# A change to a kernel

A Trainium2 kernel in raw Bass. Each change is traced through the code before it is run; then its result is given, and at the end why.

## The inputs

From the reference program:

~~~python
D_MODEL = 1024
BATCH = 1
SEQ = 1024
DEPTH = 1
MEM_LEN = 256
EXPAND = 2
D_MIX = EXPAND * D_MODEL
GLA_HEADS = 4
GLA_HEAD_K = 128
GLA_HEAD_V = 256
GLA_KEY_WIDTH = GLA_HEADS * GLA_HEAD_K
GLA_VAL_WIDTH = GLA_HEADS * GLA_HEAD_V
GLA_LOWRANK = 16
GLA_GATE_TAU = 16.0
HGRN_HEADS = 4
HGRN_HEAD_DIM = 128
HGRN_WIDTH = HGRN_HEADS * HGRN_HEAD_DIM
LB_FLOOR = 1e-30
XATTN_HEADS = 4
XATTN_HEAD_DIM = 128
XATTN_WIDTH = XATTN_HEADS * XATTN_HEAD_DIM
SPLIT_SIZES = (GLA_KEY_WIDTH, GLA_KEY_WIDTH, GLA_VAL_WIDTH, GLA_LOWRANK,
               HGRN_WIDTH, HGRN_WIDTH, HGRN_WIDTH,
               XATTN_WIDTH,
               D_MIX)
D_IN_PROJ = 6160
CHUNK = 16
NORM_EPS = 1e-6
PLE_DIM = 256
CHUNK_2 = 128
A_GROUPS = 8
A_GROUP_DIM = D_MODEL // A_GROUPS
A_WIDTH = A_GROUPS * A_GROUP_DIM
B_HEADS = 8
B_QK_DIM = 64
B_V_DIM = 2 * B_QK_DIM
B_QK_WIDTH = B_HEADS * 2 * B_QK_DIM
B_WIDTH = B_HEADS * B_V_DIM
Q_BLOCK = 128
ROPE_THETA = 10000.0
LN_EPS = 1e-5
RMS_EPS = 1e-5
def setup_inputs(seed=0):
    out = dict(first_inputs(seed))
    for name, value in second_inputs(seed + 1).items():
        if name != "x":
            out[name + "_2"] = value
    return out
def setup_inputs(seed=0):
    import zlib
    import numpy as np
    out = dict(_drawn_inputs(seed))
    spreads = {}
    factors = {'gla_b_gate': 3.449,
     'a_ln_g_2': 35.718,
     'a_ln_b_2': 64.0,
     'a_b_s_2': 8.0,
     'b_lam_q1_2': 3.693,
     'b_lam_k1_2': 8.0,
     'b_lam_q2_2': 64.0,
     'b_lam_k2_2': 64.0,
     'b_subln_g_2': 8.0}
    for name, (base, spread) in spreads.items():
        noise = np.random.default_rng([zlib.crc32(name.encode()), seed]).standard_normal(out[name].shape)
        drawn = base * np.exp(spread * noise) if base else spread * noise
        out[name] = __import__('jax').numpy.asarray(drawn.astype(out[name].dtype))
    for name, factor in factors.items():
        out[name] = (out[name] * factor).astype(out[name].dtype)
    return out
~~~

## The kernel

This version passes the check below. Parts that the changes do not touch are left out, as marked.

~~~python
from contextlib import ExitStack
import concourse.bass as bass
import concourse.mybir as mybir
import numpy as np
F32 = mybir.dt.float32
F32R = mybir.dt.float32r
I32 = mybir.dt.int32
ACT = mybir.ActivationFunctionType
ALU = mybir.AluOpType
AX = mybir.AxisListType
P = 128
TOK = 1024
D = 1024
KT = D // P
NT = TOK // P
HALF = 512
CB = 256
# ... lines 18 to 26 left out
CH = HALF // P
# ... lines 28 to 30 left out
BLK = P // 2
# ... lines 32 to 43 left out
TOTAL_BLOCKS = (6 + 2 + 9 + 1 + 3) * D // CB
# ... lines 45 to 50 left out
def build(nc, I, out):
# ... lines 52 to 66 left out
    with ctx:
        def sb(name, shape, dt=F32, where=ctx):
            return where.enter_context(nc.sbuf_tensor(name, shape, dt))
        def sem(name):
            return ctx.enter_context(nc.semaphore(name))
        ident = sb("ident", [P, P])
# ... lines 73 to 79 stand in the diff
        at_lo = sb("at_lo", [P, KT, TOK], F32R)
        w_raw = sb("w_raw", [P, 2, KT, CB])
        w_hi = [sb(f"w_hi{b}", [P, KT, CB], F32R) for b in range(2)]
        w_lo = [sb(f"w_lo{b}", [P, KT, CB], F32R) for b in range(2)]
        stage = sb("stage", [P, SLOTS, HALF])
        with ExitStack() as own:
            t4_lo = sb("t4_lo", [P, QUARTER, HALF], F32R, own)
        fill = sb("fill", [P, 2, TOK])
        fill_pairs = [fill[:, n, :].rearrange("p (a n) -> p a n", n=HALF) for n in (0, 1)]
        stage_pairs = [stage[:, n:n + 2, :] for n in (0, 2)]
        with ExitStack() as own:
# ... lines 91 to 93 left out
            w_mem = sb("w_mem", [P, 2, KT, CB], F32, own)
# ... lines 95 to 106 left out
        with ExitStack() as own:
# ... lines 108 to 115 left out
            rgt = sb("rec_gate", [P, 2, 2, HALF], F32, own)
# ... lines 117 to 121 left out
            rmx = sb("rec_mx", [P, 2, HALF], F32, own)
            rpre = sb("rec_pre", [P, 3, 2, HALF], F32, own)
            rth = fill[:, 0, :].rearrange("p (v n) -> p v n", n=HALF)
            rM = fill[:, 1, 0:KINDS * BLK].rearrange("p (l n) -> p l n", n=BLK)
        with ExitStack() as own:
            X = sb("X", [P, NT, D], F32, own)
            with ExitStack() as part:
                bc = sb("bc", [P, 2, D], F32, part)
# ... lines 130 to 143 left out
            with ExitStack() as part:
                peg = sb("ple_gate", [P, 2, HALF], F32, part)
                mpb = sb("merge_b", [P, 2, HALF], F32, part)
        mga, mgb, pT = stage[:, 0:2], stage[:, 2:4], fill
        with ExitStack() as own:
            sv0 = sb("sm_v0", [P, 2, D], F32, own)
            sgb = sb("sm_gb", [P, 2, D], F32, own)
            sws = sb("sm_ws", [P, 8, P], F32, own)
            sbs = sb("sm_bs", [P, 8, P], F32, own)
# ... lines 153 to 159 stand in the diff
                xr = sb("quarter_raw", [P, 3, QUARTER, HALF], F32, part)
            wx_hi = [sb(f"wx_hi{b}", [P, 3, QUARTER * P], F32R, own) for b in range(2)]
            wx_lo = [sb(f"wx_lo{b}", [P, 3, QUARTER * P], F32R, own) for b in range(2)]
            t4_hi = sb("t4_hi", [P, QUARTER, HALF], F32R, own)
            t1_hi, t1_lo, t2_hi, t2_lo, t3_hi, t3_lo = [sb(f"t{n}_{part_}", [P, QUARTER, HALF], F32R, own)
                                                        for n in (1, 2, 3) for part_ in ("hi", "lo")]
            xs = sb("weight_sums", [P, 3, QUARTER * P], F32, own)
            xu = sb("partial", [P, 2, HALF], F32, own)
        with ExitStack() as own:
# ... lines 169 to 185 left out
            dpre = sb("da_pre", [P, 2, 2, HALF], F32, own)
# ... lines 187 to 189 left out
        def bank(n, count=1):
            return ctx.enter_context(nc.psum_tensor(f"bank{n}", [P, count, HALF], F32))
        ps_gemm = [bank(0)[:, 0, :], bank(1)[:, 0, :]]
# ... lines 193 to 201 left out
        def give_credits(eng, engine):
            for s, credit in credits.get(engine, []):
                eng.sem_inc(s, credit)
        w_loaded = [sem("w_loaded0"), sem("w_loaded1")]
        w_high = sem("w_high")
        w_split = credited("w_split", "pool", 2)
        tile_done = credited("tile_done", "pe", 8)
        tile_out = credited("tile_out", "act", 2)
# ... lines 210 to 217 left out
        FILLED3 = FILLED2 + 2 * KT + 4
        dve_steps = [0]
        def link(dve, ins):
            dve_steps[0] += 1
            ins.then_inc(step, 1)
            dve.wait_ge(step, dve_steps[0])
        def phase_end(eng, n):
            eng.drain().then_inc(phase, 1)
            eng.wait_ge(phase, 5 * n)
        def phase_left(pe):
            pe.drain().then_inc(phase, 1)
        def root(pool, to, of, eps, sem_, between):
            shape = list(of.shape)
            pool.tensor_tensor(to, of, cols[:, eps:eps + 1].broadcast_to(shape), ALU.add).then_inc(sem_, 1)
            pool.wait_ge(sem_, between)
            pool.tensor_tensor(to, to, cols[:, ROOT:ROOT + 1].broadcast_to(shape), ALU.pow).then_inc(sem_, 1)
        class Segment:
            g, u = 0, 0
            def __init__(self, n, form, func, dest, at, scale=1.0, step=CB):
                self.n, self.form, self.func, self.dest, self.at, self.scale, self.step = n, form, func, dest, at, scale, step
# ... lines 238 to 241 left out
            def place(self, g, u, stride, it0):
                self.first, self.stride = g, stride
                self.g0, self.u0, self.at0 = g - it0 * stride, u - it0 * stride, self.at - it0 * 2 * CB
        def alternate(segs, it0):
            g, u = segs[0].first, segs[0].u0
            for n, s in enumerate(segs):
# ... lines 248 to 257 left out
        gemm_rec = [
            Segment(2, "F", ACT.Copy, feat1, GATE + 2 * CB),
            Segment(2, "F", ACT.Copy, feat1, HQ, step=GATE + 4 * CB - HQ),
            Segment(2, "T", ACT.Copy, tok1, 4 * CB),
            Segment(2, "F", ACT.Copy, feat1, HQ + CB, step=GATE + 4 * CB - HQ),
            Segment(2, "F", ACT.Copy, feat1, XQ),
            Segment(2, "F", ACT.Copy, feat1, GATE + 6 * CB),
        ]
        gemm_out = [[Segment(4, "T", None, None, 0)], [Segment(2, "T", None, None, c) for c in (0, 2 * CB)]]
# ... lines 267 to 272 left out
        gemm_before = [Segment(2, "F", ACT.Silu, feat2, ZB + 2 * CB)]
        def load_pair(sp, pair):
            for b in range(2):
                row = pair * (2 * P) + b * P
                sp.wait_ge(w_split, pair * 2 + (b + 1))
                sp.dma_start(w_raw[:, b, :, :].rearrange("p k n -> p (k n)"),
                             I["weights"][bass.ds(row if isinstance(pair, int) else sp.snap(row), P), :]
                             ).then_inc(w_loaded[b], 16)
        def load_block(sp, g):
            sp.wait_ge(w_split, g + 1)
# ... lines 283 to 287 left out
        def split_low(pool, it, b):
            pool.wait_ge(w_high, it * 2 + (b + 1))
            pool.tensor_tensor(w_lo[b][:], w_raw[:, b, :, :], w_hi[b][:].bitcast(F32),
                               ALU.subtract).then_inc(w_split, 1)
        def low_of(pool, segs):
            with pool.Fori(segs[0].first // 2 + 1, min((segs[-1].first + segs[-1].n) // 2 + 1, TOTAL_BLOCKS // 2)) as it:
                for b in range(2):
                    split_low(pool, it, b)
        def split_high(act, s, it, b):
            act.wait_ge(tile_done, it * (4 * s.stride) + (4 * (s.g0 + b) + 12))
            act.wait_ge(w_loaded[b], it * (8 * s.stride) + (s.g0 // 2 + 2) * 16)
            nc.scalar.activation(w_hi[b][:], w_raw[:, b, :, :], ACT.Copy).then_inc(w_high, 1)
        PARTS = 4
        def gemm_part(pe, s, it, b, i, part, filled=None):
            if part == 0:
                if i == 0:
                    pe.wait_ge(w_split, it * s.stride + (s.g0 + b + 3))
                pe.wait_ge(tile_out, it * (4 * s.stride) + (4 * (s.g0 + b) + i + 1))
# ... lines 306 to 308 left out
            if s.form == "F":
                f, h = i // 2, i % 2
                for k in range(part * KT // PARTS, (part + 1) * KT // PARTS):
                    wh, wl = [x[b][:, k, f * P:(f + 1) * P] for x in (w_hi, w_lo)]
                    ah, al = [x[:, k, h * HALF:(h + 1) * HALF] for x in (at_hi, at_lo)]
# ... lines 314 to 317 left out
            else:
                for n in range(part * 2 * KT // PARTS, (part + 1) * 2 * KT // PARTS):
# ... lines 320 to 322 left out
                    wh, wl = [x[b][:, k, :] for x in (w_hi, w_lo)]
                    ah, al = [x[:, k, t * P:(t + 1) * P] for x in (at_hi, at_lo)]
# ... lines 325 to 328 left out
            if part == PARTS - 1:
                last.then_inc(tile_done, 1)
        def whole_tile(pe, s, it, b, i, filled=None):
            for part in range(PARTS):
                gemm_part(pe, s, it, b, i, part, filled)
        def gemm_pe(pe, segs, filled=None):
            for s in segs:
                with pe.Fori(0, s.n // 2) as it:
                    for b in range(2):
                        for i in range(4):
                            for part in range(PARTS):
                                gemm_part(pe, s, it, b, i, part, filled if s is segs[0] and b == 0 else None)
        def evacuate(act, s, it, b, i):
            t = 4 * (s.g0 + b) + i
            act.wait_ge(tile_done, it * (4 * s.stride) + (t + 9))
            act.wait_ge(stored[i], it * (16 * s.stride) + (s.u0 + b + 1) * 16)
            nc.scalar.activation(stage[:, i, :], ps_gemm[i % 2], s.func, scale=s.scale).then_inc(tile_out, 1)
# ... lines 346 to 353 left out
            act.wait_ge(tile_out, it * (4 * s.stride) + (t + 3))
            act.dma_start(to, of).then_inc(stored[i], 16)
        def gemm_act(act, segs):
            for s in segs:
                with act.Fori(0, s.n // 2) as it:
                    for b in range(2):
                        if s.func is not None:
                            for i in range(4):
                                evacuate(act, s, it, b, i)
                        if s is not gemm_last[-1]:
                            split_high(act, s, it, b)
        class Beside:
# ... lines 366 to 369 left out
            def products(self, pe, it, slot, filled=None):
                for n in range(self.cuts[slot], self.cuts[slot + 1]):
                    pair, b, i, part = n // (8 * PARTS), n // (4 * PARTS) % 2, n // PARTS % 4, n % PARTS
# ... lines 373 to 434 left out
        gemm_last = [Segment(2, "T", None, None, c) for c in (0, 2 * CB)]
        assert Segment.g == TOTAL_BLOCKS
        def sum_tile(dve, s, it, b, i):
            dve.wait_ge(tile_done, it * 8 + (4 * (s.g0 + b) + i + 9))
            x = X[:, 2 * i:2 * i + 2, bass.ds(it * (2 * CB) + (s.at0 + b * CB), CB)]
            nc.vector.tensor_tensor(x, ps_gemm[i % 2].rearrange("p (t n) -> p t n", t=2), x, ALU.add).then_inc(tile_out, 1)
# ... lines 441 to 446 left out
        def all_stored(eng, segs):
            for n in range(SLOTS):
                eng.wait_ge(stored[n], 16 * (segs[-1].u_end + 1))
        def all_products(eng, segs):
            eng.wait_ge(tile_done, 4 * (segs[-1].first + segs[-1].n) + 8)
        def first_products(eng, segs):
            eng.wait_ge(tile_done, 4 * (segs[-1].first + segs[-1].n) + 7)
# ... lines 454 to 477 left out
        def p0_act(act):
            junk = stage[:].rearrange("p (a b) n -> p a (b n)", a=2)
            for t in range(MT + NT):
# ... lines 481 to 483 left out
                nc.scalar.activation(junk[:, t % 2], mem_in[:, t, :] if t < MT else x0[:, t - MT, :], ACT.Square,
                                     scale=D ** -0.5, accum_out=small[:, t:t + 1]).then_inc(ss_done, 1)
            act.wait_ge(consts_in, 48)
            for k in range(KT):
                act.wait_ge(mem_tp, k + 1)
                nc.scalar.activation(mem_t[:, k, :], ps_fill[k % 4][:, 0:MEM], ACT.Copy,
                                     scale=cols[:, MEMN + k:MEMN + k + 1]).then_inc(mem_ev, 1)
            for b in range(2):
                act.wait_ge(w_loaded[b], 16)
                nc.scalar.activation(w_hi[b][:], w_raw[:, b, :, :], ACT.Copy).then_inc(w_high, 1)
            for n in range(2 * KT):
                act.wait_ge(fill_tp, n + 1)
                nc.scalar.activation(at_hi[:, n % KT, n // KT * HALF:(n // KT + 1) * HALF], ps_fill[n % 4], ACT.Copy,
                                     scale=cols[:, NORM + n % KT:NORM + n % KT + 1]).then_inc(fill_hi, 1)
        def p0_dve(dve):
# ... lines 499 to 503 left out
            for n in range(2 * KT):
                k, h = n % KT, n // KT
                dve.wait_ge(fill_hi, n + 1)
                nc.vector.scalar_tensor_tensor(
                    at_lo[:, k, h * HALF:(h + 1) * HALF], ps_fill[n % 4], cols[:, NORM + k:NORM + k + 1],
                    at_hi[:, k, h * HALF:(h + 1) * HALF].bitcast(F32), ALU.mult, ALU.subtract).then_inc(fill_lo, 1)
# ... lines 510 to 541 left out
        def fill_transposes(pe, x, n0, ready, before, halves_=range(2)):
            for n in range(halves_[0] * KT, (halves_[-1] + 1) * KT):
                k, h = n % KT, n // KT
                if k == 0:
                    pe.wait_ge(ready, before + CH * (h + 1))
# ... lines 547 to 552 left out
        def p0_pool(pool):
# ... lines 554 to 557 left out
            for b in range(2):
                pool.wait_ge(w_high, b + 1)
                pool.tensor_tensor(w_lo[b][:], w_raw[:, b, :, :], w_hi[b][:].bitcast(F32),
                                   ALU.subtract).then_inc(w_split, 1)
# ... lines 562 to 580 left out
        def p1_pe(pe):
            gemm_pe(pe, gemm1[:1], lambda k, h: h * KT + k)
            pe.wait_ge(gl_low, 1)
            for h in range(2):
                for k in range(KT):
                    ah, al = [x[:, k, h * HALF:(h + 1) * HALF] for x in (at_hi, at_lo)]
# ... lines 587 to 604 left out
        def p1_act(act):
# ... lines 606 to 613 left out
            nc.scalar.activation(lbc[:, 5, :], lbc[:, 2, :], ACT.Ln, bias=1.0, scale=-1.0).then_inc(lb_act, 1)
            gemm_act(act, gemm1[:1])
            for h in range(2):
                act.wait_ge(gl_prod, h + 1)
                nc.scalar.activation(glrT[:, h * HALF:(h + 1) * HALF], ps_b[0:16, h, :], ACT.Copy).then_inc(gl_out, 1)
# ... lines 619 to 651 left out
        def gate_inputs(act, pair):
            for h in (2 * pair, 2 * pair + 1):
# ... lines 654 to 656 left out
                nc.scalar.activation(lz[:, h % 2, :], (ps_a, ps_b)[h % 2][:].rearrange("p a n -> p (a n)"),
                                     ACT.Identity, bias=cols[:, GLAB + h:GLAB + h + 1]).then_inc(z_in, 1)
        def gate_logs(act, pair, part):
            d = 4 * pair
            for h in range(2):
# ... lines 662 to 664 left out
                elif part == 1:
                    act.wait_ge(g_act, d + h + 1)
                    nc.scalar.activation(le[h][:], le[h][:], ACT.Ln, bias=1.0).then_inc(g_act, 1)
# ... lines 668 to 671 left out
        def forget_logs(act, head, part):
# ... lines 673 to 677 left out
            elif part == 1:
                act.wait_ge(g_act, a + 1)
                nc.scalar.activation(e, e, ACT.Ln, bias=1.0).then_inc(g_act, 1)
            elif part == 2:
# ... lines 682 to 685 left out
                nc.scalar.activation(e, e, ACT.Ln, bias=1.0).then_inc(g_act, 1)
# ... lines 687 to 690 left out
        def p1_dve(dve):
            nc.vector.tensor_scalar(norm_half[:], cols[:, GLAN:GLAN + 4], 0.5, None, ALU.mult)
            dve.wait_ge(gl_high, 1)
            nc.vector.tensor_tensor(gl_lo[:], gl_raw[:], gl_hi[:].bitcast(F32), ALU.subtract).then_inc(gl_low, 1)
            hl = cols[:, HLB:HLB + HEADS]
            nc.vector.tensor_tensor(lbc[:, 0, :], hl, hl, ALU.subtract).then_inc(lb_dve, 1)
# ... lines 697 to 705 left out
            for n in range(2):
# ... lines 707 to 712 left out
                for h in range(2):
# ... lines 714 to 716 left out
                    nc.vector.scalar_tensor_tensor(lg[h][:], lz[:, h, :], 0.0, le[h][:], ALU.min,
                                                   ALU.subtract).then_inc(g_dve, 1)
            first_dve(dve)
            dve.wait_ge(gl_ld, 48)
            with dve.Fori(0, HEADS) as it:
# ... lines 722 to 727 left out
                nc.vector.scalar_tensor_tensor(t, z, 0.0, e, ALU.min, ALU.subtract).then_inc(g_dve, 1)
                dve.wait_ge(g_dve, it * 8 + (d + 2))
                dve.wait_ge(k_st, it * 16 + 16)
                nc.vector.tensor_tensor(k, t, z, ALU.subtract).then_inc(g_dve, 1)
                dve.wait_ge(g_dve, it * 8 + (d + 3))
                nc.vector.tensor_scalar(z, t, diff, None, ALU.add).then_inc(g_dve, 1)
# ... lines 734 to 740 left out
                nc.vector.scalar_tensor_tensor(g, z, floor, e, ALU.add, ALU.add).then_inc(g_dve, 1)
# ... lines 742 to 1024 left out
        def gated(dve, head, mixer, c):
# ... lines 1026 to 1029 left out
            tok = slice(c % CH * P, (c % CH + 1) * P)
# ... lines 1031 to 1080 left out
        def normed(act, head, mixer, c):
# ... lines 1082 to 1084 left out
            nc.scalar.activation(ron[:, c % 2, 0:w], r_banks[c % 2][:, 0:w], ACT.Copy,
                                 scale=small[:, 8 + c:9 + c]).then_inc(r_on, 1)
# ... lines 1087 to 1093 left out
        def head_pe_rec(pe, head, mixer, after):
            w = mixer.nv * P
            for c in range(NT):
                u, tok = c // 2, slice(c % 2 * P, (c % 2 + 1) * P)
# ... lines 1098 to 1128 left out
        def rec_products(pe, head, c):
            u, tok = c // 2, slice(c % 2 * P, (c % 2 + 1) * P)
# ... lines 1131 to 1163 left out
        XSCALE = P ** -0.5
        PAIRS = HEADS // 2
# ... lines 1166 to 1255 left out
        def p3_act(act):
            all_products(act, gemm_rec)
            fill_high(act, mix_slots, 0, range(4, 5))
            for it in range(PAIRS):
                for j, hf, n in halves():
                    first, last = it == 0 and n == 0, it == PAIRS - 1 and n == 3
# ... lines 1262 to 1266 left out
                    for b in range(CH):
                        nc.scalar.activation(cp[:, b, :], ps_a[:, b // 2, (b % 2) * MEM:(b % 2 + 1) * MEM], ACT.Exp,
                                             bias=small[:, 4 + b:5 + b], scale=XSCALE,
# ... lines 1270 to 1288 left out
                    for b in range(CH):
                        nc.scalar.activation(cjunk[:, b, :], ps_6[:, b * P:(b + 1) * P], ACT.Square,
                                             scale=small[:, 16 + b:17 + b], accum_out=small[:, 20 + b:21 + b]).then_inc(c_ss, 1)
# ... lines 1292 to 1309 left out
        def p3_dve(dve):
            for it in range(PAIRS):
                for j, hf, n in halves():
                    first, last = it == 0 and n == 0, it == PAIRS - 1 and n == 3
# ... lines 1314 to 1352 left out
                    tok = slice(hf * HALF, (hf + 1) * HALF)
# ... lines 1354 to 1412 left out
        def last_sum(dve, s, n):
            dve.wait_ge(tile_done, 4 * s.first + n + 9)
            c = slice(s.at + n // 4 * CB, s.at + (n // 4 + 1) * CB)
            x = X[:, 2 * (n % 4):2 * (n % 4) + 2, c]
            nc.vector.tensor_tensor(x, ps_gemm[n % 2].rearrange("p (t n) -> p t n", t=2), x, ALU.add).then_inc(tile_out, 1)
# ... lines 1418 to 1582 left out
        def high_before(act, n):
# ... lines 1584 to 1586 left out
            nc.scalar.activation(w_hi[n][:], w_raw[:, n, :, :], ACT.Copy).then_inc(w_high, 1)
        def quarter_sums(dve, m):
# ... lines 1589 to 1593 left out
            nc.vector.tensor_tensor(u, odd, u, ALU.add).then_inc(q_dve, 1)
# ... lines 1595 to 1597 left out
            nc.vector.tensor_tensor(stage[:, 3, :], odd, u, ALU.add).then_inc(q_dve, 1)
            dve.wait_ge(q_done, PRODUCTS * m + 5)
            dve.wait_ge(q_dve, 5 * m + 4)
            nc.vector.tensor_tensor(stage[:, 3, :], even, stage[:, 3, :], ALU.add).then_inc(q_dve, 1)
# ... lines 1602 to 1605 left out
            nc.vector.tensor_tensor(stage[:, 2, :], odd, u, ALU.add).then_inc(q_dve, 1)
# ... lines 1607 to 1611 left out
            else:
                last.then_inc(tile_out, 4 * Q_N)
        def quarter_of(dve, to, kh, h):
            return nc.vector.tensor_tensor(to, quarter(at_hi, kh, h).bitcast(F32), quarter(at_lo, kh, h).bitcast(F32), ALU.add)
        def quarter_differences(dve):
# ... lines 1617 to 1620 left out
            nc.vector.tensor_tensor(b, a, b, ALU.subtract).then_inc(fill_tp, 1)
            link(dve, quarter_of(dve, c, 1, 1))
            nc.vector.tensor_tensor(a, c, a, ALU.subtract).then_inc(fill_tp, 1)
            dve.wait_ge(fill_tp, 4 * KT + 2)
            nc.vector.tensor_tensor(c, c, b, ALU.subtract).then_inc(fill_tp, 1)
            dve.wait_ge(fill_tp, 4 * KT + 3)
            for n, (raw, hi, lo) in enumerate(((b, t1_hi, t1_lo), (a, t3_hi, t3_lo), (c, t2_hi, t2_lo))):
                dve.wait_ge(fill_hi, FILLED2 + 2 * KT + n + 1)
                nc.vector.tensor_tensor(lo[:], raw, hi[:].bitcast(F32), ALU.subtract).then_inc(fill_lo, 1)
            dve.wait_ge(fill_lo, FILLED3 - 1)
            link(dve, quarter_of(dve, b, 1, 0))
            nc.vector.tensor_tensor(b, b, c, ALU.subtract).then_inc(fill_tp, 1)
            dve.wait_ge(fill_tp, 4 * KT + 4)
            dve.wait_ge(fill_hi, FILLED3)
            nc.vector.tensor_tensor(t4_lo[:], b, t4_hi[:].bitcast(F32), ALU.subtract).then_inc(fill_lo, 1)
# ... lines 1636 to 1671 left out
        DSCALE = DK ** -0.5
# ... lines 1673 to 1678 left out
        def p5_sp(sp):
            for segs in (gemm2, gemm_quarters):
                gemm_sp(sp, segs)
            sp.wait_ge(tile_done, ALL_QUARTERS + 8)
# ... lines 1683 to 1689 left out
        def p8_sp(sp):
# ... lines 1691 to 1706 left out
            sp.wait_ge(fill_lo, FILLED3 + 8)
# ... lines 1708 to 1722 left out
        def outputs_high(act, h, ks):
            for k in ks:
# ... lines 1725 to 1728 left out
                nc.scalar.activation(at_hi[:, k, half(h)], output_slice(k, h), ACT.Copy).then_inc(fill_hi, 1)
        def outputs_low(dve, h, ks):
            for k in ks:
                dve.wait_ge(fill_hi, FILLED3 + h * KT + k + 1)
                nc.vector.tensor_tensor(at_lo[:, k, half(h)], output_slice(k, h), at_hi[:, k, half(h)].bitcast(F32),
                                        ALU.subtract).then_inc(fill_lo, 1)
        def row_of(eng, n):
            return n * P if isinstance(n, int) else eng.snap(n * P)
        def queries_load(sp, head):
# ... lines 1738 to 1743 left out
            for x, swapped, at, done in ((dqx[head % 2], dqs, QF + row, d_in), (dkx[head % 2], dks, KF + row, d_in)):
                sp.dma_start(x[:], feat2[at:at + P, :]).then_inc(done, 16)
                for n in range(4):
                    other = at + (n ^ 1) * 32
                    sp.dma_start(swapped[n * 32:(n + 1) * 32, :], feat2[other:other + 32, :]).then_inc(done, 16)
# ... lines 1749 to 1755 left out
        def rope_third(eng, x, swapped, ready, done, head, third):
            to = x[head % 2]
            if third == 0:
                eng.wait_ge(ready, 160 * (head + 1))
                eng.tensor_tensor(to[:], to[:], dcos[:], ALU.mult).then_inc(done, 1)
            elif third == 1:
                eng.tensor_tensor(swapped[:], swapped[:], dsin[:], ALU.mult).then_inc(done, 1)
            else:
                eng.wait_ge(done, 3 * head + 2)
                eng.tensor_tensor(to[:], to[:], swapped[:], ALU.add).then_inc(done, 1)
# ... lines 1766 to 1794 left out
        def p5_dve(dve):
# ... lines 1796 to 1817 left out
            nc.vector.tensor_reduce(dlam[:, 0:2], dlv[:, 0:4:2, :], AX.X, ALU.add).then_inc(d_tab, 1)
# ... lines 1819 to 1826 left out
        def head_dve(dve, it, last_head):
            scores_max(dve, it, 0)
            for qb in range(NT):
# ... lines 1830 to 1838 left out
                nc.vector.scalar_tensor_tensor(da[:, 0:n], dp[:, 0, 0:n], small[:, 8:9], dp[:, 1, 0:n], ALU.mult,
                                               ALU.add).then_inc(d_a, 1)
# ... lines 1841 to 1866 left out
        def outputs_gate(dve, it, qb):
            dve.wait_ge(d_F, it * 8 + (qb + 3))
            tok = slice(qb * P, (qb + 1) * P)
            nc.vector.scalar_tensor_tensor(dy[:, tok], ps_6[:, 0:P], dlam[:, 6:7], dg[it % 2][:, tok], ALU.mult,
                                           ALU.mult).then_inc(d_y, 1)
        def scores_max(dve, it, qb):
            for m, ps in enumerate((ps_a, ps_b)):
# ... lines 1874 to 1877 left out
                nc.vector.tensor_tensor(diag, diag, causal[:], ALU.add).then_inc(d_x, 1)
                dve.wait_ge(d_x, x + 1)
                nc.vector.reduce_max(small[:, m:m + 1], flat, AX.X).then_inc(d_x, 1)
                dve.wait_ge(d_x, x + 2)
                nc.vector.tensor_scalar(small[:, 2 + m:3 + m], small[:, m:m + 1], -DSCALE, None, ALU.mult).then_inc(d_nm, 1)
        def p5_act(act):
            s = gemm2[0]
            for n in range(s.n):
# ... lines 1886 to 1895 left out
                if n == 2:
                    act.wait_ge(fill_lo, FILLED3)
# ... lines 1898 to 1918 left out
        def values_load(eng, head):
            row = head * P
            eng.dma_start(dv[head % 2][:], tok2[:, VH + row:VH + row + P].rearrange("(t p) n -> p t n", p=P)).then_inc(d_in_v, 16)
            eng.dma_start(dg[head % 2][:], feat2[ZB + row:ZB + row + P, :]).then_inc(d_in_g, 16)
# ... lines 1923 to 1960 left out
        def attention_exp(act, it, qb):
            act.wait_ge(d_a, it * 8 + (qb + 1))
            for m, ps in enumerate((ps_a, ps_b)):
                act.wait_ge(d_nm, it * 16 + (2 * qb + m + 1))
                n = (qb + 1) * P
                nc.scalar.activation(dp[:, m, 0:n], scored(ps, qb), ACT.Exp,
                                     bias=small[:, 2 + m:3 + m], scale=DSCALE,
# ... lines 1968 to 2092 left out
        def mixing_gelu(act, it, p):
            pair = branch[:, :, it * (4 * P) + p * (2 * P):it * (4 * P) + (p + 1) * (2 * P)]
            act.wait_ge(s_in_u[p], it * 16 + 16)
            nc.scalar.activation(pair, pair, ACT.Gelu).then_inc(s_f, 1)
# ... lines 2097 to 2131 left out
        def p7_dve(dve):
# ... lines 2133 to 2135 left out
            for h in range(2):
                branch_low(dve, FILLED3 + 2 * KT, h)
# ... lines 2138 to 2150 left out
        def mixing_weights(dve):
            dve.wait_ge(consts_in, 48 + 48 + 80)
            for g in range(8):
                last = nc.vector.tensor_tensor(sws[:, g, :], sws[:, g, :], swm, ALU.mult)
# ... lines 2155 to 2159 left out
        def branch_statistics(dve, it, p):
            done = it * 12 + 6 * p
            for c in range(2):
                v = sv[p][:, c, :]
                dve.wait_ge(s_f, it * 8 + VALUES[it][2 * p + c])
                if c == 1:
                    dve.wait_ge(s_st1, done + 1)
                for n in range(2):
                    last = nc.vector.bn_stats(sst[:, c, n, :], v[:, n * HALF:(n + 1) * HALF])
                last.then_inc(s_st1, 1)
        def branch_centre(dve, it, p):
            done = it * 12 + 6 * p
            for c in range(2):
                v = sv[p][:, c, :]
                mean_var = small[:, 32 + 4 * c:34 + 4 * c]
                dve.wait_ge(s_st1, done + 2)
                nc.vector.bn_aggr(mean_var, sst[:, c].rearrange("p a n -> p (a n)")).then_inc(s_st1, 1)
                dve.wait_ge(s_st1, done + 2 * c + 3)
                nc.vector.scalar_tensor_tensor(v, v, mean_var[:, 0:1], sgb[:, 0, :], ALU.subtract, ALU.mult).then_inc(s_st1, 1)
        def branch_scale(dve, it, p):
            done = it * 12 + 6 * p
            for c in range(2):
                v = sv[p][:, c, :]
                dve.wait_ge(s_st1, done + 2 * c + 4)
                dve.wait_ge(s_rs, it * 8 + (4 * p + 2 * c + 2))
                nc.vector.scalar_tensor_tensor(v, v, small[:, 34 + 4 * c:35 + 4 * c], sgb[:, 1, :], ALU.mult,
                                               ALU.add).then_inc(s_ws, 1)
        def branch_gate(dve, it, p):
            pair = branch[:, :, bass.ds(it * (4 * P) + p * (2 * P), 2 * P)]
            dve.wait_ge(s_f, it * 8 + GATES[it][p])
            nc.vector.tensor_tensor(pair, pair, sz[:], ALU.mult).then_inc(s_vn, 1)
        def branch_mixed(dve, it, j):
# ... lines 2192 to 2194 left out
            nc.vector.tensor_tensor(mix, (ps_a, ps_b)[j % 2][:].rearrange("p a (g n) -> p (a g) n", n=P), sbs[:], ALU.add).then_inc(s_vn, 1)
            dve.wait_ge(s_vn, it * 6 + MIXED[j])
            nc.vector.tensor_tensor(y, y, mix, ALU.mult).then_inc(s_y, 1)
        def branch_high(act, h):
            for k in range(KT):
                nc.scalar.activation(at_hi[:, k, half(h)], branch[:, k, half(h)], ACT.Copy).then_inc(fill_hi, 1)
        def branch_low(dve, before, h):
            for k in range(KT):
                dve.wait_ge(fill_hi, before + h * KT + k + 1)
                nc.vector.tensor_tensor(at_lo[:, k, half(h)], branch[:, k, half(h)], at_hi[:, k, half(h)].bitcast(F32),
                                        ALU.subtract).then_inc(fill_lo, 1)
        def p7_pe(pe):
            ready = lambda k, h: FILLED3 + h * KT + k
# ... lines 2208 to 2216 left out
                                                sv[j // 2][:, j % 2, g * P:(g + 1) * P], sws[:, g, :], start=True, stop=True)
                    last.then_inc(s_p, 1)
                beside_mixing.products(pe, it, 7, ready)
        m_in = [sem("m_in0"), sem("m_in1")]
        e_in = [sem("e_in0"), sem("e_in1")]
        m_gate, m_sum, e_gate, e_in_w, e_in_p = (sem(n) for n in ("m_gate", "m_sum", "e_gate", "e_in_w", "e_in_p"))
# ... lines 2223 to 2230 stand in the diff
            sp.dma_start(wple[:], I["w_ple"].rearrange("(k p) n -> p k n", p=P)).then_inc(e_in_w, 16)
        def p9_sp(sp):
            for it in range(2):
                for n in range(8):
                    row, tok = it * (4 * P) + n // 2 * P, half(n % 2)
                    sp.wait_ge(m_out, it * 8 + (n + 1))
                    for to, of in ((mga, feat2[GA:GA + D, tok]), (mgb, feat2[GB:GB + D, tok]), (mpb, prodB[:, tok])):
                        sp.dma_start(to[:, n % 2, :], of[row:row + P, :]).then_inc(m_in[n % 2], 16)
                    t = slice(n * P, (n + 1) * P)
                    sp.wait_ge(e_out, it * 8 + (n + 1))
                    sp.dma_start(peg[:, n % 2, :], tok2[t, PG:PG + D][:, half(it)]).then_inc(e_in[n % 2], 16)
                    sp.dma_start(X[:, n, half(it)], x2_dram[t, half(it)]).then_inc(e_in[n % 2], 16)
                    if n == 1:
                        load_pair(sp, it + (gemm_a[0].first // 2 + 1))
            sp.wait_ge(fill_lo, FILLED3 + 6 * KT)
            for n, of in enumerate(("ln_g", "ln_b")):
# ... lines 2247 to 2256 stand in the diff
            pe.wait_ge(s_y, NT + 2)
            s = gemm_a[0]
            with pe.Fori(0, 2) as it:
                for n in range(8):
                    for part in range(PARTS):
                        gemm_part(pe, s, it, n // 4, n % 4, part,
                                  (lambda k, h: FILLED3 + (2 + h) * KT + k) if n < 4 else None)
                    if n == 0:
                        pe.wait_ge(e_in_p, 16)
                        pe.wait_ge(e_in_w, 16)
                    pe.wait_ge(e_out, it * 8 + (n + 1))
                    for k in range(2):
                        last = nc.tensor.matmul(ps_fill[n % 2], pT[:, k, n * P:(n + 1) * P],
# ... lines 2270 to 2276 stand in the diff
                for n in range(8):
                    act.wait_ge(m_in[n % 2], it * 192 + 48 * (n // 2 + 1))
                    for x in (mga, mgb):
                        nc.scalar.activation(x[:, n % 2, :], x[:, n % 2, :], ACT.Sigmoid).then_inc(m_gate, 1)
                    act.wait_ge(e_in[n % 2], it * 128 + 32 * (n // 2 + 1))
                    nc.scalar.activation(peg[:, n % 2, :], peg[:, n % 2, :], ACT.Sigmoid).then_inc(e_gate, 1)
                    if n % 4 == 3 and (it, n) != (1, 7):
                        split_high(act, s, it, n // 4)
            first_products(act, gemm_a)
            act.wait_ge(m_out, 2 * KT + 1)
            branch_high(act, 0)
            all_products(act, gemm_a)
# ... lines 2289 to 2299 stand in the diff
                    if (it, n) == (1, 7):
                        branch_low(dve, FILLED3 + 4 * KT, 0)
                    merge(dve, it, n)
# ... lines 2303 to 2323 stand in the diff
            to = branch[:, it * 4 + n // 2, half(n % 2)]
            dve.wait_ge(m_gate, it * 16 + (2 * n + 2))
            nc.vector.tensor_tensor(b, b, p, ALU.mult).then_inc(m_sum, 1)
            dve.wait_ge(tile_done, it * 8 + (4 * s.g0 + n + 9))
            nc.vector.tensor_tensor(a, a, ps_gemm[n % 2], ALU.mult).then_inc(tile_out, 1)
            dve.wait_ge(m_sum, it * 16 + (2 * n + 1))
            dve.wait_ge(tile_out, it * 8 + (4 * s.g0 + n + 3))
            nc.vector.tensor_tensor(to, a, b, ALU.add).then_inc(m_out, 1)
            dve.wait_ge(e_gate, it * 8 + (n + 1))
            dve.wait_ge(e_prod, it * 8 + (n + 9))
            nc.vector.tensor_tensor(e, e, ps_fill[n % 2], ALU.mult).then_inc(m_sum, 1)
# ... lines 2335 to 2369 stand in the diff
            give_credits(sp, "sp")
            p0_sp(sp)
            phase_end(sp, 1)
            p1_sp(sp)
            phase_end(sp, 2)
            p2_sp(sp)
# ... lines 2376 to 2390 left out
        def _(pool):
# ... lines 2392 to 2394 left out
            low_of(pool, gemm1[:3])
            for b in range(2):
                split_low(pool, gemm1[3].first // 2 + 1, b)
            first_pool(pool)
            for b in range(2):
                split_low(pool, gemm1[3].first // 2 + 2, b)
            split_low(pool, REC_AT // 2, 0)
# ... lines 2402 to 2467 left out
def blocks(w, width=CB):
# ... lines 2469 to 2471 left out
def quarters(w, width=CB):
# ... lines 2473 to 2480 left out
def level_masks():
# ... lines 2482 to 2484 left out
    first = np.broadcast_to(np.arange(P)[:, None] < BLK, (P, BLK))
    return np.stack(masks + [i == j, first], 1).astype(np.float32).reshape(P, -1)
# ... lines 2487 to 2530 left out
    feed, I = {}, {}
# ... lines 2532 to 2534 left out
        I[name] = nc.dram_tensor(f"in_{name}", v.shape, mybir.dt.from_np(v.dtype), kind="ExternalInput").ap()
# ... lines 2536 to 2539 left out
~~~

## The check

Each version is built for the chip and then run in the instruction-level simulator with its race detector on. The run must end, and the outputs must be finite and agree with the reference within bounds. A version can fail by a data race, a semaphore race, a deadlock, NaN or inf, wrong values, a read of memory that it has not written, or a refusal by the build. The simulator fills memory that was never written with NaN and refuses most reads of bytes that still belong to an earlier tile.

## Change 1, to the kernel above

~~~diff
--- before.py
+++ after.py
@@ -73,7 +73,7 @@
         causal = sb("causal", [P, P])
         cols = sb("cols", [P, 32])
         lbc = sb("lbc", [P, 8, HEADS])
-        lst = sb("lst", [P, NT, 16])
+        lst = sb("lst", [P, NT, 28])
         small = sb("small", [P, 64])
         norm_half = sb("norm_half", [P, 4])
         at_hi = sb("at_hi", [P, KT, TOK], F32R)
@@ -153,7 +153,7 @@
             sv1 = sb("sm_v1", [P, 2, D], F32, own)
             sz = sb("sm_z", [P, 8, 2 * P], F32, own)
         sv = (sv0, sv1)
-        swm = lst[:].rearrange("p t n -> p (t n)")
+        swm = lst[:].rearrange("p t n -> p (t n)")[:, 0:P]
         sst = small[:, 40:64].rearrange("p (c a n) -> p c a n", c=2, a=2)
         with ExitStack() as own:
             with ExitStack() as part:
@@ -2223,8 +2223,8 @@
         m_out = credited("m_out", "dve", 2)
         e_prod = credited("e_prod", "pe", 8)
         e_out = credited("e_out", "dve", 2)
-        l_st, l_var, l_nb, l_x, l_g, o_st = (sem(n) for n in ("l_st", "l_var", "l_nb", "l_x", "l_g", "o_st"))
-        l_root, l_out, l_out_dve = sem("l_root"), sem("l_out"), sem("l_out_dve")
+        l_var, l_g, o_st = (sem(n) for n in ("l_var", "l_g", "o_st"))
+        l_root, l_out = sem("l_root"), sem("l_out")
         def embedding_load(sp):
             sp.wait_ge(fill_lo, FILLED3 + 2 * KT)
             sp.dma_start(pT[:], I["pT"].rearrange("(k p) n -> p k n", p=P)).then_inc(e_in_p, 16)
@@ -2247,10 +2247,7 @@
                 sp.dma_start(bc[:, n, :], I[of].partition_broadcast(P)).then_inc(bc_in, 16)
             gemm_sp(sp, gemm_last)
             for t in range(NT):
-                if t in POOL_SHIFTS:
-                    sp.wait_ge(l_out, POOL_SHIFTS.index(t) + 1)
-                else:
-                    sp.wait_ge(l_out_dve, (1, 2)[t == NT - 1])
+                sp.wait_ge(l_out, t + 1)
                 sp.dma_start(out[t * P:(t + 1) * P, :], X[:, t, :]).then_inc(o_st, 16)
             sp.wait_ge(o_st, 16 * NT)
         def p9_pe(pe):
@@ -2270,7 +2267,24 @@
                                                 wple[:, k, bass.ds(pe.snap(it * HALF), HALF)],
                                                 start=(k == 0), stop=(k == 1))
                     last.then_inc(e_prod, 1)
-            gemm_pe(pe, gemm_last, lambda k, h: FILLED3 + (4 + h) * KT + k)
+            gemm_pe(pe, gemm_last[:1], lambda k, h: FILLED3 + (4 + h) * KT + k)
+            for n in range(len(LAST_TILES)):
+                last_tile(pe, n)
+        LAST_TILES = ((0, 0), (0, 1), (1, 0), (1, 1), (0, 2), (1, 2), (0, 3), (1, 3))
+        def last_tile(pe, n):
+            g, (b, i) = gemm_last[1].first, LAST_TILES[n]
+            if i == 0:
+                pe.wait_ge(w_split, g + b + 3)
+            pe.wait_ge(tile_out, 4 * g + n + 1)
+            for j in range(2):
+                tok = slice((2 * i + j) * P, (2 * i + j + 1) * P)
+                o = ps_gemm[n % 2][:, j * CB:(j + 1) * CB]
+                for k in range(KT):
+                    wh, wl, ah, al = w_hi[b][:, k, :], w_lo[b][:, k, :], at_hi[:, k, tok], at_lo[:, k, tok]
+                    nc.tensor.matmul(o, ah, wh, start=(k == 0), stop=False)
+                    nc.tensor.matmul(o, ah, wl, start=False, stop=False)
+                    last = nc.tensor.matmul(o, al, wh, start=False, stop=(k == KT - 1))
+            last.then_inc(tile_done, 1)
         def p9_act(act):
             s = gemm_a[0]
             for it in range(2):
@@ -2289,11 +2303,7 @@
             act.wait_ge(m_out, 2 * KT + 2)
             branch_high(act, 1)
             split_high(act, s, 1, 1)
-            gemm_act(act, gemm_last)
-            for t in range(NT):
-                act.wait_ge(l_nb, t + 1)
-                nc.scalar.activation(X[:, t, :], X[:, t, :], ACT.Identity, scale=lst[:, t, 2:3],
-                                     bias=lst[:, t, 3:4]).then_inc(l_x, 1)
+            gemm_act(act, gemm_last[:1])
         def p9_dve(dve):
             for it in range(2):
                 for n in range(8):
@@ -2303,21 +2313,22 @@
             branch_low(dve, FILLED3 + 4 * KT, 1)
             dve.wait_ge(e_out, 2 * NT + 2)
             gemm_dve_add(dve, gemm_last[:1])
-            for n in range(8):
-                last_sum(dve, gemm_last[1], n)
-                if n >= 4:
-                    dve.wait_ge(tile_out, 4 * gemm_last[1].first + n + 3)
-                    pair = (2 * (n - 4), 2 * (n - 4) + 1)
-                    for t in pair:
-                        last_statistics(dve, t)
-                    for t in pair:
-                        last_bias(dve, t)
-                        if n >= 5:
-                            last_gain(dve, t - 2)
-            last_shift(dve, NT - 3, l_out_dve)
-            for t in (NT - 2, NT - 1):
-                last_gain(dve, t)
-            last_shift(dve, NT - 1, l_out_dve)
+            dve.wait_ge(w_split, gemm_last[1].first + 3)
+            split_low(dve, gemm_last[1].first // 2, 1)
+            for n, (b, i) in enumerate(LAST_TILES):
+                final_sum(dve, n)
+                for t in (2 * i, 2 * i + 1):
+                    if b:
+                        link(dve, statistics(t, 3))
+                        nc.vector.bn_aggr(lst[:, t, 0:2], lst[:, t, 4:28]).then_inc(l_var, 1)
+                    else:
+                        for part in range(3):
+                            statistics(t, part)
+                if b:
+                    for t in (2 * i, 2 * i + 1):
+                        centred(dve, t)
+                    for t in (2 * i, 2 * i + 1):
+                        normalized(dve, t)
         def merge(dve, it, n):
             s = gemm_a[0]
             a, b, p, e = mga[:, n % 2, :], mgb[:, n % 2, :], mpb[:, n % 2, :], peg[:, n % 2, :]
@@ -2335,35 +2346,31 @@
             dve.wait_ge(m_sum, it * 16 + (2 * n + 2))
             x = X[:, n, half(it)]
             nc.vector.scalar_tensor_tensor(x, x, ALPHA, e, ALU.mult, ALU.add).then_inc(e_out, 1)
-        POOL_SHIFTS = [t for t in range(NT) if t not in (NT - 3, NT - 1)]
-        def last_statistics(dve, t):
-            for n in range(2):
-                last = nc.vector.bn_stats(lst[:, t, 4 + 6 * n:10 + 6 * n], X[:, t, n * HALF:(n + 1) * HALF])
-            link(dve, last)
-            nc.vector.bn_aggr(lst[:, t, 0:2], lst[:, t, 4:16]).then_inc(l_var, 1)
-        def last_bias(dve, t):
-            dve.wait_ge(l_root, 2 * t + 2)
-            nc.vector.scalar_tensor_tensor(lst[:, t, 3:4], lst[:, t, 0:1], -1.0, lst[:, t, 2:3], ALU.mult,
-                                           ALU.mult).then_inc(l_nb, 1)
-        def last_gain(dve, t):
-            dve.wait_ge(l_x, t + 1)
+        def final_sum(dve, n):
+            g, (b, i) = gemm_last[1].first, LAST_TILES[n]
+            dve.wait_ge(tile_done, 4 * g + n + 9)
+            x = X[:, 2 * i:2 * i + 2, (2 + b) * CB:(3 + b) * CB]
+            nc.vector.tensor_tensor(x, ps_gemm[n % 2].rearrange("p (t n) -> p t n", t=2), x, ALU.add).then_inc(tile_out, 1)
+            dve.wait_ge(tile_out, 4 * g + n + 3)
+        def statistics(t, n):
+            return nc.vector.bn_stats(lst[:, t, 4 + 6 * n:10 + 6 * n], X[:, t, n * CB:(n + 1) * CB])
+        def centred(dve, t):
             if t == 0:
                 dve.wait_ge(bc_in, 48)
-            nc.vector.tensor_tensor(X[:, t, :], X[:, t, :], bc[:, 0, :], ALU.mult).then_inc(l_g, 1)
+            dve.wait_ge(l_var, t + 1)
+            nc.vector.scalar_tensor_tensor(X[:, t, :], X[:, t, :], lst[:, t, 0:1], bc[:, 0, :], ALU.subtract,
+                                           ALU.mult).then_inc(l_g, 1)
+        def normalized(dve, t):
+            dve.wait_ge(l_g, t + 1)
+            dve.wait_ge(l_root, 2 * t + 2)
+            nc.vector.scalar_tensor_tensor(X[:, t, :], X[:, t, :], lst[:, t, 2:3], bc[:, 1, :], ALU.mult,
+                                           ALU.add).then_inc(l_out, 1)
         def p9_pool(pool):
             low_of(pool, gemm_a)
-            low_of(pool, gemm_last)
+            split_low(pool, gemm_last[1].first // 2, 0)
             for t in range(NT):
                 pool.wait_ge(l_var, t + 1)
                 root(pool, lst[:, t, 2:3], lst[:, t, 1:2], E2, l_root, 2 * t + 1)
-                if t % 2 and t > 2:
-                    for before in (t - 3, t - 2):
-                        if before in POOL_SHIFTS:
-                            last_shift(pool, before, l_out)
-            last_shift(pool, NT - 2, l_out)
-        def last_shift(eng, t, done):
-            eng.wait_ge(l_g, t + 1)
-            eng.tensor_tensor(X[:, t, :], X[:, t, :], bc[:, 1, :], ALU.add).then_inc(done, 1)
         block = ctx.enter_context(nc.Block())
         @block.sync
         def _(sp):
~~~

### Trace

1. The hunks in order:
 - `lst` grows from `[P, NT, 16]` to `[P, NT, 28]`, 512 to 896 bytes per partition.
 - `swm` becomes the first 128 elements of flattened `lst`.
 - Semaphores `l_st`, `l_nb`, `l_x`, `l_out_dve` are removed. `l_out` now serves all tiles.
 - `p9_sp` waits for `l_out` at `t + 1` before each store.
 - `p9_pe` runs `gemm_last[:1]` and then eight `last_tile` calls. These touch `w_split`, `tile_out`, `tile_done` and both `ps_gemm` banks.
 - `p9_act` keeps `gemm_act` for the first segment only and drops the Identity pass.
 - `p9_dve` splits one weight block, then runs `final_sum`, `statistics`, `centred` and `normalized`.
 - `p9_pool` splits one block, then computes eight roots. `last_shift` is gone.

2. Block numbers. `TOTAL_BLOCKS` is 21 * 1024 / 256 = 84. `gemm_last` has two segments of 2 blocks and ends at 84, so their firsts are 80 and 82. `gemm_a` runs two trips of two blocks in front of that, 76 to 79. `low_of(pool, gemm_a)` covers it = 39, 40, which is blocks 78 to 81. The removed `low_of(pool, gemm_last)` covered range(41, min(43, 42)), which is it = 41, blocks 82 and 83. Now Pool runs `split_low(pool, 41, 0)` and the Vector engine `split_low(dve, 41, 1)`. Each block is split once.

3. Can two engines incrementing `w_split` confuse a wait? The credit is 2, so block 82 brings it to 85 and block 83 to 86. Before its split the Vector engine executes `dve.wait_ge(w_split, gemm_last[1].first + 3)`, which is 85. Its own increment can only be the 86th. PE waits for 85 at (0,0) and 86 at (1,0). The load of pair 41 waits for 83 and 84, both of them Pool increments. The Vector engine's wait for 85 orders the two incrementing engines.

4. Is `w_lo[1]` free when the Vector engine writes it? `split_low` waits for `w_high` 84. The Scalar engine reaches 84 in `split_high` for segment 80, b = 1, after `tile_done` 4 * 81 + 12 = 336 = 8 + 4 * 82, so every tile of block 81 is complete. It has also waited for `w_loaded[1]`, so `w_raw[1]` holds block 83. `gemm_act(act, gemm_last[:1])` still makes both high splits. The dropped segment had `func` None and was excluded by `if s is not gemm_last[-1]`, so no increment was lost. The output `w_lo` is F32R written by a Vector subtract, the same kind of operation as on `at_lo`.

5. Does the Vector engine block PE? It waits for `w_split` 85 after `gemm_dve_add(gemm_last[:1])`. Pool needs `w_high` 83, which follows block 80's tiles. `w_high` 84 follows block 81's tiles, for which PE needs from the Vector engine only `tile_out` increments already made by the segment-80 sums. Tiles n = 0, 1 of `last_tile` need `w_split` 85 and free banks. Tile 2 needs the Vector split, which is issued before `final_sum(0)`. No cycle.

6. Banks. After block 81 `tile_out` is 2 + 328 = 330.
 - n = 0 waits for 329: tile 326, the previous user of bank 0, is out.
 - n = 1 waits for 330.
 - n = 2 waits for 331, `final_sum(0)`.
 - n = 7 waits for 336, which is `final_sum(5)`, the previous user of bank 1.
 `final_sum(n)` waits for `tile_done` 328 + n + 9, equal to 8 + 328 + n + 1. Its following wait, 328 + n + 3, is its own increment. All counts agree.

7. The matmuls. For each j, `o` is 256 fp32 columns of one 2 KiB bank. `ah` is 128 by 128 and `wh` 128 by 256. Each k contributes hi*hi, hi*lo and lo*hi. Does the j = 1 start damage j = 0? The Trainium skill's PSUM page says the first matmul of a group clears written bits, not data, over the bank. The j = 0 group has finished by then, so its sums remain. PE matmuls complete in program order, so the single increment on `last` covers both halves. For n = 5, (1, 2), tokens are tiles 4 and 5 and columns 768:1024, matching `X[:, 4:6, 3 * CB:4 * CB]`.

8. Is every column of X complete when read? Order is (0,0),(0,1),(1,0),(1,1),(0,2),(1,2),(0,3),(1,3). Each (0,i) precedes (1,i). Columns 0:512 come from segment 80. At n = 0 the wait for `tile_out` 331 covers those sums and the new one, so statistics parts 0, 1, 2 read finished data. Part 3 runs after the (1,i) sum. No statistic reads early.

9. Do the statistics fit and reach `bn_aggr`? Part n writes 4 + 6n to 10 + 6n; part 3 ends at 28, the new width. `bn_aggr` reads 4:28, four sets of six over 256 elements each. Only part 3 is linked. Parts 0 to 2 were issued earlier on the Vector queue. The Trainium skill's PSUM page calls that queue strict FIFO, and its VectorE page says that the next op does not start until the pipe empties, and that one intervening op or a semaphore removes the stale read. Here the linked part 3 stands between as well. The link's wait on part 3, a later instruction of that queue, closes the read of the older parts.

10. The normalisation. `bn_aggr` increments `l_var` in t order 0..7. Pool's root brings `l_root` to 2t + 2. `centred` waits for `l_var` t + 1 and writes (X - mean) * g. `normalized` waits for `l_g` t + 1 and `l_root` 2t + 2 and writes X * root + b. For n = 2: t = 0, 1 give `l_g` 1, 2, then `l_out` 1, 2. For n = 7: t = 6, 7 give `l_g` 7, 8, then `l_out` 8. The algebra equals the old scale, bias, gain and shift. The statistics read of X is followed by a link before `centred` overwrites it. `bc_in` 48, waited at t = 0, covers both `ln_g` and `ln_b`, now both read on this engine.

11. Stores. SP waits for `l_out` t + 1. Increments come from one in-order engine in t order, and later sums touch other token tiles than the one being stored. `final_sum(3)` writes tiles 2 and 3 while 0 and 1 are stored. Disjoint.

12. `swm` keeps 128 contiguous elements per partition, now within tiles 0 to 4 of `lst`. Its reader `mixing_weights` is on the Vector engine, long before the bn_stats that overwrite it. The line that loads it is left out. Other users of the removed semaphores would be in left-out lines; those printed are all replaced.

13. Space grows by 384 bytes in every scope. The quarter scope, taking `QUARTER` as 4 and `SLOTS` as 4: small tensors now about 2464, large ones 122880, `fill` 8192, own tensors 92160, in all 225696 bytes. That is 3680 below 224 KiB. The old kernel already held about 225312 there, above the 208 KiB left with the descriptor scratch, so on these sizes the scratch is not being reserved in full. Several other scopes have left-out lines, so their totals cannot be formed.

14. Weighing. No race, cycle or wrong index appears. The riskiest new access is the Vector engine's write of `w_lo[1]` together with its `w_split` increment, closed by `dve.wait_ge(w_split, gemm_last[1].first + 3)` and the `w_high` wait in `split_low`. The residual doubt is space in unprinted scopes. The forecast is a pass.

Verdict before the run: it passes the check (chance of passing: 88 in 100).

### Result

The version passed the check. It also gave the right result on a Trainium2 chip.

## Why change 1 passed

A near version failed with a semaphore race:

~~~text
SemaphoreRace: DVE (I-10884) increments semaphore 103:w_split from 85 to 86 and is not ordered after PE (I-25797)'s wait for it >= 85, which can be met by Pool (I-2173) (incremented it to 85) and also by this update: on hardware the wait may pass after either.
~~~

From that version to this one:

~~~diff
--- before.py
+++ after.py
@@ -2314,4 +2314,5 @@
             dve.wait_ge(e_out, 2 * NT + 2)
             gemm_dve_add(dve, gemm_last[:1])
+            dve.wait_ge(w_split, gemm_last[1].first + 3)
             split_low(dve, gemm_last[1].first // 2, 1)
             for n, (b, i) in enumerate(LAST_TILES):
~~~

The riskiest place is `w_split`, which now has two incrementing engines for the last two weight blocks. The credit is 2, so Pool's `split_low(pool, gemm_last[1].first // 2, 0)` brings it to 85 for block 82. The Vector engine's `split_low(dve, gemm_last[1].first // 2, 1)` brings it to 86 for block 83. PE waits for 85 before its first tile of block 82, and for 86 before block 83.

In the near version, only `w_high` at 84 stood before the Vector increment. The Scalar engine issues that step without waiting for Pool's block 82 split, so the Vector increment could come first. PE's wait for 85 could then be met while `w_lo[0]` was still unwritten. The message says this: the DVE increment "from 85 to 86" is not ordered after PE's wait, which Pool or DVE can meet.

The one added line, `dve.wait_ge(w_split, gemm_last[1].first + 3)`, waits for 82 + 3 = 85. The Vector increment now follows Pool's, so only Pool can raise the count to 85. The deciding rule fits the message: for a `wait_ge`, an increment that the wait did not count but that can also meet it must be ordered after that wait or after the increments that the wait counted. No cycle follows, because Pool's split needs `w_high` at 83 and PE's first two last tiles do not need the Vector split.

The trace in hindsight. The forecast was right. Step 3 decided it: increments 85 and 86, and the Vector engine's wait for 85 that orders them. Steps 5 and 6 closed the deadlock and bank risks, and their counts of 329, 330, 331 and 336 recompute. Step 13 rests on assumed values of `QUARTER` and `SLOTS` and on space in scopes whose lines are left out; the pass settles that the build finds room. Step 12 leaves the line that loads `swm` unseen; the pass settles that its load and use agree with the new slice.

To carry over. When part of a counted sequence of increments moves to a second engine, check that this engine's own increment is ordered after the first engine's last increment, or else after each wait that does not count it, so that no wait can be met by an increment that it did not count.
